# A change to a kernel

A Trainium2 kernel in Tile. Each change is traced through the code before it is run; then its result is given, and at the end why.

## The inputs

From the reference program:

~~~python
D_MODEL = 1024
BATCH = 1
SEQ = 256
DEPTH = 1
DA_HEADS = 8
DA_HEAD_DIM = 64
DA_V_DIM = 2 * DA_HEAD_DIM
DA_QK_W = DA_HEADS * 2 * DA_HEAD_DIM
DA_V_W = DA_HEADS * DA_V_DIM
Q_BLOCK = 128
DIL_PAIRS = ((128, 1), (512, 4), (2048, 16))
DIL_HEADS_PER_GROUP = 4
DIL_HEADS = DIL_HEADS_PER_GROUP * len(DIL_PAIRS)
DIL_HEAD_DIM = 64
DIL_W = DIL_HEADS * DIL_HEAD_DIM
DIL_OUT_W = DIL_HEADS_PER_GROUP * DIL_HEAD_DIM
N_BRANCH = 2
IN_COLS = 2 * DA_QK_W + DA_V_W + 3 * DIL_W + N_BRANCH * D_MODEL
ROPE_THETA = 500000.0
ROT_DIM = 16
D_FF = 2816
EPS = 1e-6
NEG = -1e30
N_META = 16
D_HY = 512
HY_GROUPS = 8
HY_SHORT = 3
HY_EMB = 33
HY_BANDS = (HY_EMB - 1) // 2
HY_FFN = 64
HY_TARGET = 1e-2
HY_DECAY_HI = 0.3
HY_DECAY_LO = 1.5
D_RG = 1024
RG_HEADS = 8
RG_HEAD_DIM = D_RG // RG_HEADS
RG_CONV = 4
RG_C = 8.0
PEER_HEADS = 8
N_KEYS = 128
N_EXPERTS = N_KEYS * N_KEYS
D_KEY = 256
D_HALF = D_KEY // 2
PEER_TOPK = 16
PEER_CHUNK = 16
D_IN = 3 * D_HY + 2 * D_RG + 2 * D_MODEL
def setup_inputs(seed=0):
    out = dict(first_inputs(seed))
    for name, value in second_inputs(seed + 1).items():
        if name != "x":
            out[name + "_2"] = value
    return out
def setup_inputs(seed=0):
    import zlib
    import numpy as np
    out = dict(_drawn_inputs(seed))
    spreads = {}
    factors = {'g_final_2': 8.287,
     'g_mix_2': 2.815,
     'b_gate_2': 7.675,
     'hy_conv_b_2': 2.895,
     'hy_b1_2': 2.889,
     'hy_freq_2': 8.0,
     'rg_gate_b_2': 27.47,
     'g_ffn_2': 30.728,
     'rg_conv_b_2': 6.03}
    for name, (base, spread) in spreads.items():
        noise = np.random.default_rng([zlib.crc32(name.encode()), seed]).standard_normal(out[name].shape)
        drawn = base * np.exp(spread * noise) if base else spread * noise
        out[name] = __import__('jax').numpy.asarray(drawn.astype(out[name].dtype))
    for name, factor in factors.items():
        out[name] = (out[name] * factor).astype(out[name].dtype)
    return out
~~~

## The kernel

This version passes the check below. Parts that the changes do not touch are left out, as marked.

~~~python
import math
from contextlib import ExitStack
from itertools import chain
import numpy as np
import concourse.bass as bass
from concourse import mybir
from concourse._compat import with_exitstack
F32 = mybir.dt.float32
F32R = mybir.dt.float32r
BF16 = mybir.dt.bfloat16
I32 = mybir.dt.int32
U32 = mybir.dt.uint32
AF = mybir.ActivationFunctionType
ALU = mybir.AluOpType
AX = mybir.AxisListType
PSUM = bass.MemoryType.PSUM
D = 1024
T = 256
META = 16
L = T + META
NFF = 22
EPS = 1e-6
NEG = -1e30
THETA = 500000.0
LAG = 4
KORD = (0, 2, 4, 6, 1, 3, 5, 7)
SWAP = list(range(8, 16)) + list(range(8)) + list(range(16, 32))
HALVES = (slice(0, 512), slice(512, 1024))
FREE_ACC, FREE_MM = ("tr", "tr", "acc", "acc"), ("tr", "tr", "mm", "mm")
DA_SCALE = 0.125
LAM_INIT = 0.8 - 0.6 * math.exp(-0.3 * 0)
TC = ((0, 91), (91, 91), (182, 90))
NF = L + 1
FC = 91
RAW, NH, NL, AHEAD = 3, 4, 4, 4
MAGIC = 12582912.0
INV2PI = float(np.float32(1.0 / (2.0 * math.pi)))
TWO_PI = 2.0 * math.pi
PI_A = float(np.float32(6.28125))
PI_B = float(np.float32(TWO_PI - 6.28125))
PI_C = float(np.float32(TWO_PI - 6.28125 - float(np.float32(TWO_PI - 6.28125))))
PRE1, PREM, PRE2, MIX, FFN = range(5)
POST1, POSTM, POST2, FINAL = range(4)
def _col_blocks(w, nk, per):
    k, c = w.shape
    a = w.reshape(nk, 128, c // (128 * per), per, 128).transpose(2, 1, 3, 0, 4)
    return a.reshape(-1, 128, 1024)
def _row_blocks(w):
    return w.reshape(-1, 128, 1024)
def _ffn_stream(w_gu, w_down):
    gu = _col_blocks(w_gu, 8, 1)
    dn = _row_blocks(w_down)
    out = []
    for j in range(NFF):
        out += [gu[j], gu[NFF + j]]
        if 0 < j < NFF - 2:
            out.append(dn[j - 1])
    out += dn[NFF - 3], dn[NFF - 2], dn[NFF - 1]
    return out
GATES_A = 2
MIX_ORDER = [(0, 0), (0, 1), (0, 2), (1, 0), (1, 1), (1, 2)]
def _stream(a):
# ... lines 63 to 65 left out
    units += [_row_blocks(va)[k] for k in KORD]
    qb, kb = _col_blocks(qa, 8, 1), _col_blocks(ka, 8, 1)
    for h in range(8):
        units += [qb[h], kb[h]]
    qb, kb = _col_blocks(qd, 8, 1), _col_blocks(kd, 8, 1)
    vb = vd.reshape(2, 4, 128, 3, 256).transpose(3, 0, 2, 1, 4).reshape(6, 128, 1024)
    gab, gbb = _col_blocks(ga, 8, 1), _col_blocks(gb, 8, 1)
    gates = [w for c in range(8) for w in (gab[c], gbb[c])]
    for n, (s, g) in enumerate(MIX_ORDER):
        units += [qb[2 * g + s], kb[2 * g + s]]
        if n == 2:
            units += list(vb) + gates[:2 * GATES_A]
# ... lines 78 to 96 left out
COLS = {}
# ... lines 98 to 100 left out
    def put(name, x):
        nonlocal n
        COLS[name] = n
        n += x.shape[1]
        parts.append(x.astype(np.float32, copy=False))
    def chan(x):
        return np.ascontiguousarray(x.reshape(-1, 128).T)
    def pad(x):
        return np.concatenate([x, np.zeros((128 - x.shape[0], x.shape[1]), np.float32)], axis=0)
# ... lines 110 to 129 left out
def _constants():
# ... lines 131 to 142 left out
    f = np.arange(NF)
    ang = 2.0 * math.pi * ((t[:, None] * f[None, :]) % (2 * L)) / (2 * L)
    fwd = np.zeros((91, 2, 3, NF), np.float32)
    dec = np.zeros((91, 3, 512), np.float32)
# ... lines 147 to 149 left out
    for i, (t0, n) in enumerate(TC):
        fwd[:n, 0, i] = np.cos(ang[t0:t0 + n])
        fwd[:n, 1, i] = np.sin(ang[t0:t0 + n])
        dec[:n, i] = decay[t0:t0 + n]
    c["dft"] = fwd
# ... lines 155 to 158 left out
    for i in range(3):
        a = ang[META:, i * FC:(i + 1) * FC].T
        ww = wf[i * FC:(i + 1) * FC, None] / (2 * L)
        inv[:, 0, i] = ww * np.cos(a)
# ... lines 163 to 167 left out
    c["zT"] = np.ascontiguousarray(z.T)
    c["iota"] = np.broadcast_to(np.arange(128, dtype=np.float32), (128, 128)).copy()
    return c
def host_layout(a):
    a = {k: np.ascontiguousarray(v) for k, v in a.items()}
    d = {}
    d["x"] = a["x"][0]
    d["pos"] = a["positions"]
    d["ws"], d["us"], d["vs"] = _stream(a)
    d["meta"] = a["meta_2"]
# ... lines 178 to 187 left out
class Stream:
    def __init__(self, nc, pool, srcs):
        self.nc, self.pool = nc, pool
        self.src = [s[i] for s in srcs for i in range(s.shape[0])]
        self.raw, self.out = {}, {}
        self.loaded = self.done = self.used = 0
        self.pool_every = 0
    def load_to(self, n):
        while self.loaded < min(n, len(self.src)):
            t = self.pool.tile([128, 1024], F32, tag="raw", name="raw", bufs=RAW)
            self.nc.sync.dma_start(t, self.src[self.loaded])
            self.raw[self.loaded] = t
            self.loaded += 1
    def split_to(self, n):
        nc = self.nc
        while self.done < min(n, len(self.src)):
# ... lines 204 to 206 left out
            h = self.pool.tile([128, 1024], F32R, tag="wh", name="wh", bufs=NH)
            lo = self.pool.tile([128, 1024], F32R, tag="wl", name="wl", bufs=NL)
# ... lines 209 to 213 left out
            self.load_to(i + 1 + RAW)
    def next(self, ahead=AHEAD):
        i = self.used
        self.used += 1
        self.split_to(i + ahead)
        return self.out.pop(i)
class Pump:
    def __init__(self):
        self.active = []
    def add(self, gen):
        self.active.append(gen)
    def step(self):
        for g in list(self.active):
            try:
                next(g)
            except StopIteration:
                self.active.remove(g)
    def drain(self):
        while self.active:
            self.step()
@with_exitstack
def body(ctx, tc, a, o, upto=99):
    nc = tc.nc
    ctx.enter_context(tc.manual_schedule())
    P0 = ctx.enter_context(tc.tile_pool(name="p0", bufs=1))
    PS = ctx.enter_context(tc.tile_pool(name="ps", bufs=1, space=PSUM))
    ws = Stream(nc, P0, [a["ws"], a["us"], a["vs"]])
    pump = Pump()
    def psum(tag):
        return PS.tile([128, 512], F32, tag=tag, name=tag, bufs={"mm": 2, "acc": 3, "od": 1, "tr": 2}[tag])
    def accs():
        return [psum("acc"), psum("acc"), psum("acc"), psum("od")]
    def cols(name, i=0, n=1):
        k = COLS[name] + i
        return col_t[:, k:k + n]
    def mm3(out, lh, ll, rh, rl, start, stop):
        nc.tensor.matmul(out, lh, rh, start=start, stop=False)
        nc.tensor.matmul(out, lh, rl, start=False, stop=False)
        nc.tensor.matmul(out, ll, rh, start=False, stop=stop)
    def gemm_w(out, w, xs, nk=8, base=0):
        h, lo = w
        for n in range(nk):
            sl = slice((base + n) * 128, (base + n + 1) * 128)
            mm3(out, h[:, sl], lo[:, sl], xs[0][n], xs[1][n], n == 0, n == nk - 1)
    def gemm_pair(outs, xs, shared=False):
        ws_ = [ws.next(), ws.next(AHEAD - 1)]
        for low in range(2):
            for n, k in enumerate(KORD):
# ... lines 262 to 270 left out
    def keep_busy(n):
        pt = psum("mm")
        for _ in range(n):
            nc.tensor.matmul(pt[:, :128], ident, ident, start=True, stop=True)
    def gemm_rows(acc, w, xh, xl, start, stop):
        h, lo = w
        for tt in range(2):
            ts_ = slice(tt * 128, tt * 128 + 128)
            for hf in range(2):
                cs = slice(hf * 512, hf * 512 + 512)
                mm3(acc[2 * tt + hf], xh[:, ts_], xl[:, ts_], h[:, cs], lo[:, cs], start, stop)
    def split(h, lo, src, eng=None):
        nc.scalar.copy(h, src)
        (eng or nc.vector).tensor_tensor(lo, src, h.bitcast(F32), op=ALU.subtract)
    xctx = ctx.enter_context(ExitStack())
    PX = xctx.enter_context(tc.tile_pool(name="px", bufs=1))
    ident = P0.tile([128, 128], F32, name="ident")
    col_t = P0.tile([128, a["cols"].shape[1]], F32, name="col_t")
    nhalf = P0.tile([128, 16], F32, name="nhalf")
    hT = P0.tile([128, 8, L], F32R, tag="hT", name="hT")
    lT = P0.tile([128, 8, L], F32R, tag="lT", name="lT")
    x = PX.tile([128, 2, D], F32, name="x")
# ... lines 293 to 300 left out
    def gain(i, pool):
        g = pool.tile([128, D], F32, tag="gain", name="gain", bufs=1)
        nc.gpsimd.dma_start(g, a["gains"][i:i + 1, :].to_broadcast([128, D]))
        return g
    xs_all = ([hT[:, k, :] for k in range(8)], [lT[:, k, :] for k in range(8)])
    xs_x = ([hT[:, k, META:L] for k in range(8)], [lT[:, k, META:L] for k in range(8)])
    def inv_root(r, s, eps):
        p, n = r.shape
        nc.gpsimd.tensor_scalar(r, s, eps, None, op0=ALU.add)
        nc.gpsimd.tensor_tensor(r, r, nhalf[:p, :n], op=ALU.pow)
    def row_sum(pool, src, p=128):
        sq = pool.tile([128, D], F32, tag="junk", name="junk", bufs=1)
        r = pool.tile([128, 1], F32, tag="rstd", name="rstd", bufs=4)
        nc.scalar.activation(sq[:p], src, AF.Square, scale=1.0 / 32.0, accum_out=r[:p])
        return r[:p]
    def finish(acc, ops):
        for n, i in ((0, 0), (0, 1), (1, 0), (1, 1), (0, 2), (0, 3), (1, 2), (1, 3)):
            (h, lo), xh, xl = ops[n]
            ts_, cs = slice(i // 2 * 128, i // 2 * 128 + 128), slice(i % 2 * 512, i % 2 * 512 + 512)
            mm3(acc[i], xh[:, ts_], xl[:, ts_], h[:, cs], lo[:, cs], False, n == 1)
    class RowNorm:
        def __init__(self, pool, src, junk, factor=1.0):
            self.src, self.sq = src, junk
            self.k, self.eps = 1.0 / (32.0 * factor), EPS / (factor * factor)
            self.ss = pool.tile([128, 2], F32, tag="ssq2", name="ssq2", bufs=4)
            self.r = pool.tile([128, 1], F32, tag="rstd", name="rstd", bufs=4)
        def half(self, hf):
            nc.scalar.activation(self.sq, self.src(hf), AF.Square, scale=self.k, accum_out=self.ss[:, hf:hf + 1])
            if hf == 0:
                nc.gpsimd.tensor_scalar(self.ss[:, :1], self.ss[:, :1], self.eps, None, op0=ALU.add)
        def root(self):
            nc.gpsimd.tensor_tensor(self.r, self.ss[:, :1], self.ss[:, 1:2], op=ALU.add)
            nc.gpsimd.tensor_tensor(self.r, self.r, nhalf[:, :1], op=ALU.pow)
            return self.r
    def close(pool, acc, g, factor, gi, tags, early=lambda n: None):
        pts = [psum(t) for t in tags]
        jk = pool.tile([128, 512], F32, tag="junk", name="junk", bufs=1)
        nx = [RowNorm(pool, lambda hf, tt=tt: x[:, tt, HALVES[hf]], jk) for tt in range(2)]
        ny = g is not None and [RowNorm(pool, lambda hf, tt=tt: acc[2 * tt + hf], jk, factor) for tt in range(2)]
        ys = [pool.tile([128, D], F32, tag="xn", name="xn", bufs=2) for tt in range(2)]
        def gained(tt):
            for hf, sl in enumerate(HALVES):
                nc.vector.tensor_tensor(ys[tt][:, sl], acc[2 * tt + hf], g[:, sl], op=ALU.mult)
        def update(tt, r):
            for sl in HALVES:
                nc.vector.scalar_tensor_tensor(x[:, tt, sl], ys[tt][:, sl], r, x[:, tt, sl], op0=ALU.mult, op1=ALU.add)
        def added(tt):
            for hf, sl in enumerate(HALVES):
                nc.vector.tensor_tensor(x[:, tt, sl], acc[2 * tt + hf], x[:, tt, sl], op=ALU.add)
        def turn(tt, r, act):
            y = ys[tt]
            nc.vector.tensor_scalar(y[:, HALVES[0]], x[:, tt, HALVES[0]], r, None, op0=ALU.mult)
            if act:
                nc.scalar.activation(y[:, HALVES[1]], x[:, tt, HALVES[1]], AF.Copy, scale=r)
            else:
                nc.vector.tensor_scalar(y[:, HALVES[1]], x[:, tt, HALVES[1]], r, None, op0=ALU.mult)
            if tt == 0:
                keep_busy(8 if acc is None else 6 if g is None else 16)
            for k in range(8):
                c = k % 2 * T + tt * 128
                nc.tensor.transpose(pts[k // 2][:, c:c + 128], y[:, k * 128:k * 128 + 128], ident)
        if g is not None:
            for hf in range(2):
                ny[0].half(hf)
            gained(0)
            update(0, ny[0].root())
            for hf in range(2):
                ny[1].half(hf)
            gained(1)
            r = ny[1].root()
        elif acc is not None:
            added(0)
        for hf in range(2):
            nx[0].half(hf)
        r0 = nx[0].root()
        if g is not None:
            update(1, r)
        elif acc is not None:
            added(1)
        nx[1].half(0)
        turn(0, r0, False)
        nx[1].half(1)
        r1 = nx[1].root()
        early(1)
        turn(1, r1, True)
        early(2)
        for k in KORD:
            c = k % 2 * T
            evac_norm(pts[k // 2][:, c:c + T], k, gi, META, T)
    def evac_norm(src, k, gi, c0, n):
        h, lo = hT[:, k, c0:c0 + n], lT[:, k, c0:c0 + n]
        g = cols("g_pre", gi * 8 + k)
        nc.scalar.activation(h, src, AF.Copy, scale=g)
        nc.vector.scalar_tensor_tensor(lo, src, g, h.bitcast(F32), op0=ALU.mult, op1=ALU.subtract)
    def norm_meta(pool, gi):
        meta = pool.tile([META, D], F32, name="meta")
        nc.gpsimd.dma_start(meta, a["meta"])
        yield
        r = row_sum(pool, meta, META)
        yield
        inv_root(r, r, EPS)
        nc.vector.tensor_scalar(meta, meta, r, None, op0=ALU.mult)
        yield
        pt = psum("tr")
        for k in range(8):
            nc.tensor.transpose(pt[:, k * META:k * META + META], meta[:, k * 128:k * 128 + 128], ident[:META, :META])
        yield
        for k in range(8):
            evac_norm(pt[:, k * META:k * META + META], k, gi, 0, META)
            if k == 3:
                yield
    def ffn(pool, gpost, gi, tags):
        acc = accs()
        hs = {}
        def down(j):
            ah, al = hs.pop(j)
            gemm_rows(acc, ws.next(), ah, al, j == 0, j == NFF - 1)
        for j in range(NFF):
            pt = psum("mm")
            if j:
                gemm_w(pt[:, :T], ws.next(), xs_x)
                gemm_w(pt[:, T:], ws.next(), xs_x)
            else:
                gemm_pair((pt[:, :T], pt[:, T:]), xs_x, True)
            s = pool.tile([128, T], F32, tag="silu", name="silu", bufs=2)
            nc.scalar.activation(s, pt[:, :T], AF.Silu)
            av = pool.tile([128, T], F32, tag="av", name="av", bufs=2)
            nc.vector.tensor_tensor(av, s, pt[:, T:], op=ALU.mult)
            ah = pool.tile([128, T], F32R, tag="ah", name="ah", bufs=3)
            al = pool.tile([128, T], F32R, tag="al", name="al", bufs=3)
            split(ah, al, av)
            hs[j] = (ah, al)
            if 0 < j < NFF - 2:
                down(j - 1)
            pump.step()
        pump.drain()
        down(NFF - 3)
        finish(acc, [(ws.next(AHEAD - n), *hs.pop(j)) for n, j in enumerate((NFF - 2, NFF - 1))])
        close(pool, acc, gpost, 0.5, gi, tags)
    def dump():
        for tt in range(2):
            nc.sync.dma_start(o[tt * 128:(tt + 1) * 128, :], x[:, tt, :])
    def range_reduce(pool, out, arg, shift, shape):
        k = pool.tile(shape, F32, tag="rr_k", name="rr_k", bufs=1)
        nc.vector.tensor_scalar(k, arg, INV2PI, shift / TWO_PI, op0=ALU.mult, op1=ALU.add)
        nc.vector.tensor_scalar(k, k, MAGIC, None, op0=ALU.add)
        nc.vector.tensor_scalar(k, k, -MAGIC, None, op0=ALU.add)
        nc.vector.scalar_tensor_tensor(out, k, -PI_A, arg, op0=ALU.mult, op1=ALU.add)
        nc.vector.scalar_tensor_tensor(out, k, -PI_B, out, op0=ALU.mult, op1=ALU.add)
        nc.vector.scalar_tensor_tensor(out, k, -PI_C, out, op0=ALU.mult, op1=ALU.add)
        if shift:
            nc.vector.tensor_scalar(out, out, shift, None, op0=ALU.add)
        nc.vector.tensor_scalar(out, out, 3.1415925, -3.1415925, op0=ALU.min, op1=ALU.max)
    mctx = ctx.enter_context(ExitStack())
    MC = mctx.enter_context(tc.tile_pool(name="mc", bufs=1))
    identb = MC.tile([128, 128], BF16, name="identb")
    masks = MC.tile([128, 3, 2, T], BF16, name="masks")
    posi = MC.tile([128, T], I32, name="posi")
    ropeC = MC.tile([128, T], F32, name="ropeC")
    ropeS = MC.tile([128, T], F32, name="ropeS")
    ones = MC.tile([64, 128], F32, name="ones")
    lprod = MC.tile([64, 2], F32, name="lprod")
    lexp = MC.tile([128, 2], F32, name="lexp")
    nlam = MC.tile([128, 1], F32, name="nlam")
    def mixer_tables(FP):
        nc.gpsimd.dma_start(identb, a["identb"])
        nc.gpsimd.dma_start(masks, a["masks"])
        nc.gpsimd.dma_start(posi, a["pos"].to_broadcast([128, T]))
        ang = FP.tile([128, T], F32, name="ang")
        nc.vector.tensor_copy(ang, posi)
        nc.vector.tensor_scalar(ang, ang, cols("inv"), None, op0=ALU.mult)
        yield
        yield
        range_reduce(FP, ropeS, ang, 0.0, [128, T])
        yield
        range_reduce(FP, ropeC, ang, math.pi / 2, [128, T])
        nc.scalar.activation(ropeS, ropeS, AF.Sin)
        nc.scalar.activation(ropeC, ropeC, AF.Sin)
        nc.vector.tensor_scalar(ropeS, ropeS, cols("sign"), None, op0=ALU.mult)
        yield
        nc.gpsimd.memset(ones, 1.0)
        nc.gpsimd.tensor_tensor(lprod, cols("lam", 0, 2)[:64], cols("lam", 2, 2)[:64], op=ALU.mult)
        yield
        lps = psum("tr")
        nc.tensor.matmul(lps[:, :2], ones, lprod, start=True, stop=True)
        yield
        nc.scalar.activation(lexp, lps[:, :2], AF.Exp)
        nc.vector.tensor_tensor(nlam, lexp[:, 1:2], lexp[:, 0:1], op=ALU.subtract)
        nc.vector.tensor_scalar(nlam, nlam, -LAM_INIT, None, op0=ALU.add)
    def first_splits(n):
        ws.pool_every = 1
        ws.split_to(n)
        ws.pool_every = 0
    with tc.tile_pool(name="ffn1", bufs=1) as FP:
        close(FP, None, None, 1.0, PRE1, FREE_ACC, first_splits)
        pump.add(mixer_tables(FP))
        ffn(FP, gain(POST1, FP), PREM, FREE_MM)
    if upto == 1:
        return dump()
    with tc.tile_pool(name="mix", bufs=1) as MP:
        va = MP.tile([128, 2, D], F32, tag="va", name="va")
        ov = MP.tile([128, 2, 8, 128], F32, name="ov")
        oaH = MP.tile([128, 8, T], F32R, name="oaH")
        oaL = MP.tile([128, 8, T], F32R, name="oaL")
        vz = MP.tile([128, 2, 12, 128], F32, name="vz")
        kdiag = [MP.tile([128, 2, T], F32, name=f"kdiag{i}") for i in range(3)]
        for t in kdiag:
            nc.gpsimd.memset(t, 0.0)
        nc.gpsimd.memset(vz, 0.0)
        kd_n = [0]
        acc = accs()
        for n, k in enumerate(KORD):
            gemm_rows(acc, ws.next(), hT[:, k, META:L], lT[:, k, META:L], n == 0, n == 7)
        for tt in range(2):
            for hf in range(2):
                sl = slice(hf * 512, hf * 512 + 512)
                if hf:
                    nc.scalar.copy(va[:, tt, sl], acc[2 * tt + hf])
                else:
                    nc.vector.tensor_copy(va[:, tt, sl], acc[2 * tt + hf])
        def qk_block(qk, i):
            pt = psum("mm")
            gemm_w(pt[:, :T], ws.next(), xs_x)
            nc.scalar.copy(qk[:, i, :], pt[:, :T])
        def qk_tile():
            return MP.tile([128, 2, T], F32, tag="qk", name="qk", bufs=3)
        def rope_pair(qk, res):
            sw = MP.tile([128, 2, T], F32, tag="sw", name="sw", bufs=2)
            kd = kdiag[kd_n[0] % 3]
            kd_n[0] += 1
            yield
            nc.vector.stream_shuffle(sw, qk, SWAP)
            yield
            nc.gpsimd.tensor_tensor(qk, qk, ropeC[:, None, :].to_broadcast([128, 2, T]), op=ALU.mult)
            nc.vector.tensor_tensor(sw, sw, ropeS[:, None, :].to_broadcast([128, 2, T]), op=ALU.mult)
            qr = MP.tile([128, T], F32, tag="qr", name="qr", bufs=2)
            nc.vector.tensor_tensor(qr, qk[:, 0], sw[:, 0], op=ALU.add)
            for c in range(2):
                ps_ = slice(c * 64, c * 64 + 64)
                nc.vector.tensor_tensor(kd[ps_, c, :], qk[ps_, 1], sw[ps_, 1], op=ALU.add)
            res.append((qr, kd))
            yield
        def scores(qr, kd, mask):
            out = []
            for qt in range(2):
                sc = psum("acc")
                if mask is not None:
                    nc.tensor.matmul(sc, identb, masks[:, mask, qt][:, None, :].to_broadcast([128, 2, T]),
                                     start=True, stop=False)
                nc.tensor.matmul(sc, qr[:, qt * 128:qt * 128 + 128], kd.rearrange("p a t -> p (a t)"),
                                 start=mask is None, stop=True)
                out.append(sc.rearrange("p (a t) -> p a t", a=2))
            return out
        def exps(sc, e, mx, nb, ls):
            for qt in range(2):
                nc.vector.tensor_reduce(mx[:, qt, :], sc[qt], axis=AX.X, op=ALU.max)
                nc.vector.tensor_scalar(nb[:, qt, :], mx[:, qt, :], -DA_SCALE, None, op0=ALU.mult)
                for c in range(2):
                    nc.scalar.activation(e[:, qt, c, :], sc[qt][:, c, :], AF.Exp, bias=nb[:, qt, c:c + 1],
                                         scale=DA_SCALE, accum_out=ls[:, qt, c:c + 1])
        def transpose4(src):
            pt = psum("tr")
            v = pt.rearrange("p (k q) -> p k q", k=2)
            for qt in range(2):
                for kc in range(2):
                    nc.tensor.transpose(v[:, kc, qt * 128:qt * 128 + 128],
                                        src[:, qt, kc * 128:kc * 128 + 128], ident)
            return v
        def diff_head(h, qk):
            res = []
            yield from rope_pair(qk, res)
            qr, kd = res[0]
            sc = scores(qr, kd, None)
            yield
            e = MP.tile([128, 2, 2, T], F32, tag="e", name="e", bufs=2)
            mx = MP.tile([128, 2, 2], F32, tag="mx", name="mx", bufs=2)
            nb = MP.tile([128, 2, 2], F32, tag="nb", name="nb", bufs=2)
            ls = MP.tile([128, 2, 2], F32, tag="ls", name="ls", bufs=2)
            exps(sc, e, mx, nb, ls)
            yield
            nc.vector.reciprocal(ls, ls)
            nc.vector.tensor_scalar(nb[:, :, 1], ls[:, :, 1], nlam, None, op0=ALU.mult)
# ... lines 583 to 589 left out
            aT = MP.tile([128, 2, T], F32, tag="aT", name="aT", bufs=2)
# ... lines 591 to 602 left out
        def subln():
            while len(heads_done) < 8:
                yield
            sq = MP.tile([128, 2, 8, 128], F32, tag="big", name="sq", bufs=1)
            ss = MP.tile([128, 2, 8], F32, name="ss")
# ... lines 608 to 617 left out
            for c in range(4):
                sl = (slice(None), c // 2, slice(4 * (c % 2), 4 * (c % 2) + 4))
                nc.gpsimd.tensor_tensor(ov[sl], ov[sl], ss[sl][:, :, None].to_broadcast([128, 4, 128]), op=ALU.mult)
                yield
            while lock[:1] != [0]:
# ... lines 623 to 644 left out
        odH = MP.tile([128, 2, T], F32R, name="odH")
        odL = MP.tile([128, 2, T], F32R, name="odL")
        dl = {}
        def dil_scores(s, g, qk):
# ... lines 649 to 654 left out
            if g == 0:
                dl[s] = (MP.tile([128, 3, 2, 2, T], F32, tag="big2", name="ed", bufs=1),
                         MP.tile([128, 3, 2, 2], F32, tag="mxd", name="mxd", bufs=2),
                         MP.tile([128, 3, 2, 2], F32, tag="nbd", name="nbd", bufs=2),
                         MP.tile([128, 3, 2, 2], F32, tag="lsd", name="lsd", bufs=2))
# ... lines 660 to 664 left out
            m = MP.tile([128, 2, 2], F32, tag="md", name="md", bufs=2)
            nc.vector.tensor_tensor(m, mx[:, 0], mx[:, 1], op=ALU.max)
            nc.vector.tensor_tensor(m, m, mx[:, 2], op=ALU.max)
            nc.vector.tensor_tensor(mx, mx, m[:, None, :, :].to_broadcast([128, 3, 2, 2]), op=ALU.subtract)
            nc.scalar.activation(mx, mx, AF.Exp, scale=DA_SCALE)
            nc.vector.tensor_tensor(ls, ls, mx, op=ALU.mult)
            nc.vector.tensor_tensor(m, ls[:, 0], ls[:, 1], op=ALU.add)
            nc.vector.tensor_tensor(m, m, ls[:, 2], op=ALU.add)
            nc.vector.reciprocal(m, m)
            nc.vector.tensor_tensor(mx, mx, m[:, None, :, :].to_broadcast([128, 3, 2, 2]), op=ALU.mult)
            for gg in range(3):
                for c in range(2):
# ... lines 677 to 686 left out
            for n in range(8):
                if 1 <= n <= 6:
                    es[n - 1] = MP.tile([128, 2, T], F32, tag="eT", name="eT", bufs=2)
# ... lines 690 to 702 left out
        def gate_blocks(c0, c1):
            if not sg:
                sg.extend(MP.tile([128, 8, T], F32, tag=t, name=f"sg_{t}") for t in ("va", "big"))
            for c in range(c0, c1):
                for i in range(2):
                    pt = psum("mm")
                    gemm_w(pt[:, :T], ws.next(), xs_x)
                    if i:
                        nc.scalar.copy(sg[i][:, c, :], pt[:, :T])
                    else:
                        nc.vector.tensor_copy(sg[i][:, c, :], pt[:, :T])
                    pump.step()
        for n, (s, g) in enumerate(MIX_ORDER):
# ... lines 716 to 721 left out
            if n == 2:
                pump.add(subln())
                for gg in range(3):
                    pt = psum("mm")
                    for kh in range(2):
                        h, lo = ws.next()
                        for tt in range(2):
                            for k in range(4):
# ... lines 730 to 746 left out
        for c in range(8):
            pt = psum("mm")
            gemm_w(pt[:, :T], ws.next(), oxs)
            nc.vector.tensor_tensor(sg[0][:, c, :], pt[:, :T], sg[0][:, c, :], op=ALU.mult)
            pump.step()
# ... lines 752 to 754 left out
        def merge_out():
            c, m = merged.pop(0)
            split(hT[:, c:c + 2, META:L], lT[:, c:c + 2, META:L], m)
        for b in range(4):
            if b % 2 == 0:
                w = ws.next()
            pt = psum("acc")
            for j in range(2):
                gemm_w(pt[:, j * T:j * T + T], w, dxs, nk=2, base=2 * (2 * (b % 2) + j))
            c = 2 * b
            m = MP.tile([128, 2, T], F32, tag="xn", name="mg", bufs=2)
# ... lines 766 to 773 left out
        for k in range(6):
            gemm_rows(acc, ws.next(), hT[:, k, META:L], lT[:, k, META:L], k == 0, False)
        finish(acc, [(ws.next(AHEAD - n), hT[:, k, META:L], lT[:, k, META:L]) for n, k in enumerate((6, 7))])
        close(MP, acc, g, 1.0, PRE2, FREE_ACC)
    mctx.close()
# ... lines 779 to 781 left out
    PH = hctx.enter_context(tc.tile_pool(name="ph", bufs=1))
    dft = PH.tile([91, 2, 3, NF], F32, name="dft")
    idft = PH.tile([91, 2, 3, T], F32, name="idft")
    spec = PH.tile([91, 2, 3, 512], F32, name="spec")
    nc.gpsimd.dma_start(dft, a["dft"])
    nc.gpsimd.dma_start(idft, a["idft"])
    cdec = PH.tile([128, 16], F32, name="cdec")
    ncd = PH.tile([128, 16], F32, name="ncd")
# ... lines 790 to 802 left out
    def filt(HP):
        decay = HP.tile([91, 3, 512], F32, name="decay")
        zT = HP.tile([33, L], F32, name="zT")
        w1 = HP.tile([33, 64], F32, name="w1")
        w2 = HP.tile([64, 64], F32, name="w2")
        w3 = HP.tile([65, 1024], F32, name="w3")
        skip = HP.tile([1, 512], F32, name="skip")
        for t, n in ((decay, "decay"), (zT, "zT"), (w1, "hy_w1"), (w2, "hy_w2"), (w3, "hy_w3"), (skip, "skip")):
            nc.gpsimd.dma_start(t, a[n])
        hd = HP.tile([65, L], F32, name="hd")
        hr = HP.tile([64, L], F32, name="hr")
        nc.gpsimd.memset(hd, 1.0)
        yield
        for n, (w, src) in enumerate(((w1, zT), (w2, hd[:64]))):
# ... lines 817 to 821 left out
            ha = HP.tile([64, L], F32, tag="ha", name="ha", bufs=1)
# ... lines 823 to 825 left out
        ks = HP.tile([91, 3, 512], F32, name="ks")
        kd = HP.tile([91, 3, 512], F32, name="kd")
        kf = HP.tile([91, 512], F32, name="kf")
        kb = HP.tile([91, 512], F32, name="kb")
# ... lines 830 to 852 left out
    with tc.tile_pool(name="ffn2", bufs=1) as FP:
        pump.add(chain(rg_decay(), norm_meta(FP, MIX), filt(FP)))
        ffn(FP, gain(POST2, FP), MIX, FREE_ACC)
    if upto == 3:
        return dump()
    with tc.tile_pool(name="b2", bufs=1) as BP:
        rxp = BP.tile([128, 8, L + 6], F32, tag="rxp", name="rxp")
        nc.gpsimd.memset(rxp, 0.0)
        xc = [BP.tile([128, 8, L], F32, name=f"xc{d}") for d in range(2)]
        rr = BP.tile([128, 8, L], F32, tag="rr", name="rr")
        ii = BP.tile([128, 8, L], F32, tag="ii", name="ii")
        aa = BP.tile([128, 8, L], F32, name="aa")
        got = {"rx": 0, "conv": 0, "hy": 0, "sig": False}
        def rg_taps(b, first):
            for d in range(2):
                out = xc[d][:, b, :]
                for j in ((0,) if first else (1, 2, 3)):
                    off = 3 - j if d == 0 else 3 + j
                    src = rxp[:, b, off:off + L]
                    w = cols("rg_w", (d * 4 + j) * 8 + b)
                    if first:
                        nc.gpsimd.tensor_scalar(out, src, w, cols("rg_b", d * 8 + b), op0=ALU.mult, op1=ALU.add)
                    else:
                        nc.vector.scalar_tensor_tensor(out, src, w, out, op0=ALU.mult, op1=ALU.add)
        def rg_conv():
            for b in range(9):
                while got["rx"] <= min(b, 7):
                    yield
                if b:
                    rg_taps(b - 1, False)
                    got["conv"] = b
                if b < 8:
                    rg_taps(b, True)
                yield
        def gate_load(d):
            gate_w = BP.tile([128, 16, 128], F32, tag="gate_w", name="gate_w")
            nc.scalar.dma_start(gate_w, a["gate_w"][:, d * 16:d * 16 + 16, :])
            return gate_w
        def gate_mm(d, gate_w, b):
            pts = []
            for g in range(2):
                pt = psum("od" if b % 2 and g else "acc")
                nc.tensor.matmul(pt[:, :L], gate_w[:, g * 8 + b, :], xc[d][:, b, :], start=True, stop=True)
                pts.append(pt)
            return pts
        def gate_out(d, pts, b):
            for g, dst in ((0, rr), (1, ii)):
                nc.scalar.activation(dst[:, b, :], pts[g][:, :L], AF.Sigmoid,
                                     bias=cols("gate_b", (d * 2 + g) * 8 + b))
        def rg_gates(d, gate_w):
            for b in range(8):
                while got["conv"] < min(b + 3, 8):
                    yield
                pts = gate_mm(d, gate_w, b)
                yield
                gate_out(d, pts, b)
# ... lines 909 to 926 left out
        def rg_scan(d, b):
            nc.vector.tensor_tensor(rr[:, b, :], rr[:, b, :], xc[d][:, b, :], op=ALU.mult)
            if d == 0:
                nc.vector.tensor_tensor_scan(xc[d][:, b, :], aa[:, b, :], rr[:, b, :], 0.0, op0=ALU.mult, op1=ALU.add)
            else:
                nc.vector.tensor_tensor_scan(xc[d][:, b, ::-1], aa[:, b, ::-1], rr[:, b, ::-1], 0.0,
                                             op0=ALU.mult, op1=ALU.add)
                nc.gpsimd.tensor_tensor(xc[0][:, b, META:], xc[0][:, b, META:], xc[1][:, b, META:], op=ALU.add)
        glg = []
        late = []
        def gate_sigmoid(b):
            t = glg[b // 8][:, b % 8, :]
            nc.scalar.activation(t, t, AF.Sigmoid, bias=cols("b_gate", b))
# ... lines 940 to 967 left out
        for b in range(8):
            if b < 2:
                pt = first[b]
            else:
                pt = psum("mm")
                ws.pool_every = 2
                gemm_w(pt[:, :L], ws.next(), xs_all)
            nc.scalar.copy(rxp[:, b, 3:3 + L], pt[:, :L])
            pump.step()
            got["rx"] = b + 1
        hyp = BP.tile([128, L + 2], F32, name="hyp0"), BP.tile([128, L + 2], F32, name="hyp1")
        for t in hyp:
            nc.gpsimd.memset(t, 0.0)
        hu = BP.tile([128, 12, L], F32, tag="hu", name="hu")
        vt = BP.tile([91, 3, 512], F32, name="vt")
        hyH = BP.tile([128, 4, T], F32R, tag="meta", name="hyH")
        hyL = BP.tile([128, 4, T], F32R, tag="gain", name="hyL")
        def hyena():
# ... lines 986 to 992 left out
            for f in range(3):
# ... lines 994 to 1001 left out
                us = BP.tile([91, 2, 512], F32, tag="junk", name="us", bufs=1)
                tmp = BP.tile([91, 2, 512], F32, tag="xn", name="tmp", bufs=2)
# ... lines 1004 to 1024 left out
        for n in range(12):
            blk = 4 + n if n < 8 else n - 8
            pt = psum("mm")
            gemm_w(pt[:, :L], ws.next(), xs_all)
            t = hyp[n % 2]
            nc.scalar.copy(t[:, 1:1 + L], pt[:, :L])
            out = hu[:, n, :]
            for j in range(3):
                w = cols("hy_w", j * 12 + blk)
                if j == 0:
                    nc.vector.tensor_scalar(out, t[:, 0:L], w, cols("hy_b", blk), op0=ALU.mult, op1=ALU.add)
                else:
                    nc.vector.scalar_tensor_tensor(out, t[:, j:j + L], w, out, op0=ALU.mult, op1=ALU.add)
            if 4 <= n < 8:
                nc.gpsimd.tensor_tensor(out, out, hu[:, n - 4, :], op=ALU.mult)
            if n == 9:
                pump.add(hyena())
            pump.step()
        for b in range(16):
            if b % 8 == 0:
                glg.append(BP.tile([128, 8, T], F32, tag="rxp" if b else "glg", name=f"glg{b // 8}"))
            pt = psum("mm")
            gemm_w(pt[:, :T], ws.next(), xs_x)
            if got["sig"]:
                nc.scalar.activation(glg[b // 8][:, b % 8, :], pt[:, :T], AF.Sigmoid, bias=cols("b_gate", b))
            else:
                nc.scalar.copy(glg[b // 8][:, b % 8, :], pt[:, :T])
                late.append(b)
            pump.step()
        while got["hy"] < 4:
            pump.step()
        ws.pool_every = 0
        while late[:1] and late[0] < 8:
            gate_sigmoid(late.pop(0))
        hxs = ([hyH[:, k, :] for k in range(4)], [hyL[:, k, :] for k in range(4)])
        th = BP.tile([128, 8, T], F32, tag="hu", name="th")
        def hy_out(i):
            pt = psum("mm")
            w = ws.next()
            for j in range(2):
                gemm_w(pt[:, j * T:j * T + T], w, hxs, nk=4, base=4 * j)
            nc.vector.tensor_tensor(th[:, 2 * i:2 * i + 2, :], pt.rearrange("p (a t) -> p a t", a=2),
                                    glg[0][:, 2 * i:2 * i + 2, :], op=ALU.mult)
        for i in range(3):
            hy_out(i)
            pump.step()
            pump.step()
        pump.drain()
        while late:
            gate_sigmoid(late.pop(0))
        yrH = BP.tile([128, 8, T], F32R, tag="rr", name="yrH")
        yrL = BP.tile([128, 8, T], F32R, tag="ii", name="yrL")
        for b in range(8):
            pt = psum("mm")
            gemm_w(pt[:, :T], ws.next(), xs_x)
            y = BP.tile([128, T], F32, tag="mg", name="yg", bufs=2)
            nc.scalar.activation(y, pt[:, :T], AF.Gelu_apprx_tanh)
            nc.vector.tensor_tensor(y, y, xc[0][:, b, META:], op=ALU.mult)
            split(yrH[:, b, :], yrL[:, b, :], y)
        hy_out(3)
        merged = []
        def merge_out():
            c, m = merged.pop(0)
            split(hT[:, c, META:L], lT[:, c, META:L], m)
        rxs = ([yrH[:, k, :] for k in range(8)], [yrL[:, k, :] for k in range(8)])
        for c in range(8):
            pt = psum("mm")
            gemm_w(pt[:, :T], ws.next(), rxs)
            m = BP.tile([128, T], F32, tag="mg", name="mg", bufs=2)
            nc.vector.tensor_tensor(m, pt[:, :T], glg[1][:, c, :], op=ALU.mult)
            nc.gpsimd.tensor_tensor(m, m, th[:, c, :], op=ALU.add)
            merged.append((c, m))
            if c:
                merge_out()
        merge_out()
        acc = accs()
        for k in range(6):
            gemm_rows(acc, ws.next(), hT[:, k, META:L], lT[:, k, META:L], k == 0, False)
        finish(acc, [(ws.next(AHEAD - n), hT[:, k, META:L], lT[:, k, META:L]) for n, k in enumerate((6, 7))])
        close(BP, acc, None, 1.0, FFN, FREE_ACC)
    hctx.close()
    if upto == 4:
        return dump()
    res = nc.dram_tensor("res", (T, D), F32, kind="Internal").ap()
    for tt in range(2):
        nc.sync.dma_start(res[tt * 128:(tt + 1) * 128, :], x[:, tt, :])
    xctx.close()
    PP = ctx.enter_context(tc.tile_pool(name="peer", bufs=1))
    DP = ctx.enter_context(tc.tile_pool(name="dp", bufs=1, space=bass.MemoryType.DRAM))
    iota = PP.tile([128, 128], F32, name="iota")
    nc.gpsimd.dma_start(iota, a["iota"])
    eT = [PP.tile([128, 3, 128], F32, name=f"eT{tt}") for tt in range(2)]
    stored = [DP.tile([128, 8 if i < 15 else 4, T], F32, name=f"act{i}") for i in range(16)]
    def experts_in(i, between=pump.step):
        pt = psum("mm")
        gemm_w(pt[:, :T], ws.next(), xs_x)
        between()
        gemm_w(pt[:, T:], ws.next(), xs_x)
        st = PP.tile([128, 2, T], F32, tag="st", name="st", bufs=2)
        last[i] = st
        nc.scalar.activation(st, pt.rearrange("p (e t) -> p e t", e=2), AF.Gelu_apprx_tanh)
        if i < 62:
            nc.scalar.dma_start(stored[i // 4][:, 2 * (i % 4):2 * (i % 4) + 2, :], st)
    last = {}
    n_in = [0]
    with tc.tile_pool(name="route", bufs=1) as RP:
        keys = RP.tile([128, 16, 128], F32, name="keys")
        nc.gpsimd.dma_start(keys, a["keys"])
        v = RP.tile([128, 2, 16, 16], F32, name="v")
        vi = RP.tile([128, 2, 16, 16], U32, name="vi")
        def top16(val, idx, src, n):
            scr = RP.tile([128, 256], F32, tag="scr", name="scr", bufs=1)
            nc.vector.max(val[:, 0:8], src)
            nc.vector.max_index(idx[:, 0:8], val[:, 0:8], src)
            nc.vector.match_replace(scr[:, :n], val[:, 0:8], src, -3.0e38)
            nc.vector.max(val[:, 8:16], scr[:, :n])
            nc.vector.max_index(idx[:, 8:16], val[:, 8:16], scr[:, :n])
        def key_scores(b, qb):
            pt = psum("acc")
            for tt in range(2):
                nc.tensor.matmul(pt[:, tt * 128:tt * 128 + 128], qb[:, tt * 128:tt * 128 + 128], keys[:, b, :],
                                 start=True, stop=True)
            yield
            for tt in range(2):
                top16(v[:, tt, b], vi[:, tt, b], pt[:, tt * 128:tt * 128 + 128], 128)
        first = [psum("mm"), psum("mm")]
        gemm_pair([pt[:, :T] for pt in first], xs_x)
        for b in range(16):
            if b < 2:
                pt = first[b]
            else:
                pt = psum("mm")
                ws.pool_every = 2
                gemm_w(pt[:, :T], ws.next(), xs_x)
            qb = RP.tile([128, T], F32, tag="qb", name="qb", bufs=2)
            nc.scalar.copy(qb, pt[:, :T])
            pump.step()
            pump.add(key_scores(b, qb))
        def route(tt):
            B4 = [128, 8, 16, 16]
            vf = RP.tile([128, 16, 16], F32, tag="vf", name="vf", bufs=1)
            nc.vector.tensor_copy(vf, vi[:, tt])
            cand = RP.tile([128, 8, 256], F32, tag="cand", name="cand")
            vv = v[:, tt].rearrange("p (h two) k -> p h two k", two=2)
            fv = vf.rearrange("p (h two) k -> p h two k", two=2)
            nc.gpsimd.tensor_tensor(cand.rearrange("p h (i j) -> p h i j", i=16),
                                    vv[:, :, 0, :, None].to_broadcast(B4),
                                    vv[:, :, 1, None, :].to_broadcast(B4), op=ALU.add)
            cs = RP.tile([128, 8, 16], F32, tag="cs", name="cs", bufs=1)
            ci = RP.tile([128, 8, 16], U32, tag="ci", name="ci", bufs=1)
            yield
            yield
            for h in range(8):
                top16(cs[:, h], ci[:, h], cand[:, h], 256)
                yield
            ee = RP.tile([128, 3, 8, 16], F32, tag="ee", name="ee", bufs=1)
            ex = RP.tile([128, 8, 16], F32, tag="ex", name="ex", bufs=1)
            nc.vector.tensor_tensor(ex, cs, cs[:, :, 0:1].to_broadcast([128, 8, 16]), op=ALU.subtract)
            nc.scalar.activation(ex, ex, AF.Exp)
            pos = RP.tile([128, 2, 8, 16], F32, tag="pos", name="pos", bufs=1)
            cf = RP.tile([128, 8, 16], F32, tag="cf", name="cf", bufs=1)
            nc.vector.tensor_copy(cf, ci)
            nc.vector.tensor_scalar(pos[:, 0], cf, 1.0 / 16.0, -7.5 / 16.0, op0=ALU.mult, op1=ALU.add)
            nc.vector.tensor_scalar(pos[:, 0], pos[:, 0], MAGIC, None, op0=ALU.add)
            nc.vector.tensor_scalar(pos[:, 0], pos[:, 0], -MAGIC, None, op0=ALU.add)
            nc.vector.scalar_tensor_tensor(pos[:, 1], pos[:, 0], -16.0, cf, op0=ALU.mult, op1=ALU.add)
            sm = RP.tile([128, 8], F32, tag="sm", name="sm", bufs=1)
            nc.vector.tensor_reduce(sm, ex, axis=AX.X, op=ALU.add)
            nc.vector.reciprocal(sm, sm)
            nc.vector.tensor_tensor(ee[:, 2], ex, sm[:, :, None].to_broadcast([128, 8, 16]), op=ALU.mult)
            yield
            for p in range(2):
                oh = RP.tile([128, 8, 16, 16], F32, tag="oh", name="oh")
                nc.vector.tensor_tensor(oh, pos[:, p, :, :, None].to_broadcast(B4),
                                        iota[:, None, None, :16].to_broadcast(B4), op=ALU.is_equal)
                yield
                nc.gpsimd.tensor_tensor(oh, oh, fv[:, :, p, None, :].to_broadcast(B4), op=ALU.mult)
                yield
                yield
                nc.vector.tensor_reduce(ee[:, p], oh, axis=AX.X, op=ALU.add)
                yield
            pt = psum("tr")
            for n in range(3):
                nc.tensor.transpose(pt[:, n * 128:n * 128 + 128], ee[:, n].rearrange("p h k -> p (h k)"), ident)
            yield
            nc.scalar.copy(eT[tt], pt[:, :384].rearrange("p (n t) -> p n t", n=3))
        def route_all():
            yield
            for tt in range(2):
                yield from route(tt)
        pump.add(route_all())
        while pump.active:
            experts_in(n_in[0])
            n_in[0] += 1
            pump.step()
        ws.pool_every = 0
    with tc.tile_pool(name="dense", bufs=1) as GP:
        gd = GP.tile([128, 128, T], F32, name="gd")
        wp = GP.tile([128, 2, 128], F32R, name="wp")
        def weights_dense():
            ohs = {}
            for t in range(T + LAG):
                if t < T:
                    tt, tl = divmod(t, 128)
                    if tl == 0:
                        split(wp[:, 0], wp[:, 1], eT[tt][:, 2])
                    o1 = GP.tile([128, 128], F32R, tag="oh1", name="oh1", bufs=5)
                    oh = GP.tile([128, 2, 128], F32R, tag="ow", name="oh2", bufs=6)
                    nc.gpsimd.tensor_scalar(o1, iota, eT[tt][:, 0, tl:tl + 1], None, op0=ALU.is_equal)
                    nc.vector.scalar_tensor_tensor(oh, iota[:, None, :].to_broadcast([128, 2, 128]),
                                                   eT[tt][:, 1, tl:tl + 1],
                                                   wp[:, :, tl:tl + 1].bitcast(F32).to_broadcast([128, 2, 128]),
                                                   op0=ALU.is_equal, op1=ALU.mult)
                    ohs[t] = (o1, oh)
                u = t - LAG
                if u >= 0:
                    if u % 2 == 0:
                        pt = psum("acc")
                    o1, oh = ohs.pop(u)
                    nc.tensor.matmul(pt[:, u % 2 * T:u % 2 * T + T], o1, oh.rearrange("p n e -> p (n e)"),
                                     start=True, stop=True)
                    if u % 2 == 1:
                        v = pt.rearrange("p (t n e) -> p n e t", t=2, n=2)
                        g = gd[:, :, u - 1:u + 1]
                        nc.scalar.copy(g, v[:, 1])
                        nc.vector.tensor_tensor(g, v[:, 0], g, op=ALU.add)
                yield
        pump.add(weights_dense())
        ws.pool_every = 4
        left = 128 - 2 * n_in[0]
        total = T + LAG
        busy = left - 4
        def paced(i):
            for _ in range(min(i + 1, busy) * total // busy - min(i, busy) * total // busy):
                pump.step()
        sv = {}
        def fetch(b):
            if b < 16:
                sv[b] = P0.tile([128, 8, T], F32, tag="lT" if b % 2 else "hT", name="sv")
                nc.gpsimd.dma_start(sv[b][:, :8 if b < 15 else 4, :], stored[b])
        order = list(range(124, 128)) + list(range(124))
        def act_split(n):
            e = order[n]
            src = last[e // 2] if e >= 124 else sv[e // 8][:, e % 8 - e % 2:e % 8 - e % 2 + 2, :]
            if e % 2 == 0:
                nc.gpsimd.tensor_tensor(src, src, gd[:, e:e + 2, :], op=ALU.mult)
            ah = GP.tile([128, T], F32R, tag="ow", name="ah", bufs=6)
            al = GP.tile([128, T], F32R, tag="ow", name="al", bufs=6)
            split(ah, al, src[:, e % 2])
            if e % 8 == 7 and e < 120:
                fetch(e // 8 + 2)
            return ah, al
        for i in range(left // 2):
            experts_in(n_in[0] + i, lambda: paced(2 * i))
            paced(2 * i + 1)
            if i == left // 2 - 2:
                pump.drain()
                ws.pool_every = 0
                nxt = [act_split(0), act_split(1)]
        fetch(0)
        fetch(1)
        acc = accs()
        for n in range(126):
            nxt.append(act_split(n + 2))
            ah, al = nxt.pop(0)
            gemm_rows(acc, ws.next(), ah, al, n == 0, False)
        gf = P0.tile([128, D], F32, tag="raw", name="gf", bufs=RAW)
        nc.scalar.dma_start(gf, a["gains"][FINAL:FINAL + 1, :].to_broadcast([128, D]))
        x2 = [P0.tile([128, D], F32, tag="raw", name="x2", bufs=RAW) for tt in range(2)]
        for tt in range(2):
            nc.scalar.dma_start(x2[tt], res[tt * 128:(tt + 1) * 128, :])
        finish(acc, [(ws.next(), *nxt[n]) for n in range(2)])
        jk = P0.tile([128, 1024], F32, tag="wh", name="jk", bufs=NH)
        ys = [P0.tile([128, D], F32, tag="wl", name="ys", bufs=NL) for tt in range(2)]
        rs = [None, None]
        def scaled(tt, hf):
            y = ys[tt][:, HALVES[hf]]
            if hf:
                nc.scalar.activation(y, y, AF.Copy, scale=rs[tt])
            else:
                nc.vector.tensor_scalar(y, y, rs[tt], None, op0=ALU.mult)
            (nc.scalar if tt and hf else nc.sync).dma_start(o[tt * 128:tt * 128 + 128, HALVES[hf]], y)
# ... lines 1307 to 1319 left out
def kernel(**inputs):
# ... lines 1321 to 1324 left out
    data = host_layout({k: np.asarray(v) for k, v in inputs.items()})
    arrays, args = {}, {}
    for name, v in data.items():
        arrays[f"in_{name}_dram"] = v
        args[name] = nc.dram_tensor(f"in_{name}_dram", v.shape, mybir.dt.from_np(v.dtype), kind="ExternalInput").ap()
    out = nc.dram_tensor("out_0_dram", (T, D), F32, kind="ExternalOutput").ap()
# ... lines 1331 to 1335 left out
~~~

## The check

Each version is built for the chip and then run in the instruction-level simulator with its race detector on. The run must end, and the outputs must be finite and agree with the reference within bounds. A version can fail by a data race, a semaphore race, a deadlock, NaN or inf, wrong values, a read of memory that it has not written, or a refusal by the build. The simulator fills memory that was never written with NaN and refuses most reads of bytes that still belong to an earlier tile. Tile gives a tile its slot at its first write; tiles of one tag take their slots in the order in which the code first writes them, while other ready work may be reordered; a deadlock over slots is found when the kernel is built.

## Change 1, to the kernel above

~~~diff
--- before.py
+++ after.py
@@ -1112,7 +1112,6 @@
     PP = ctx.enter_context(tc.tile_pool(name="peer", bufs=1))
     DP = ctx.enter_context(tc.tile_pool(name="dp", bufs=1, space=bass.MemoryType.DRAM))
     iota = PP.tile([128, 128], F32, name="iota")
-    nc.gpsimd.dma_start(iota, a["iota"])
     eT = [PP.tile([128, 3, 128], F32, name=f"eT{tt}") for tt in range(2)]
     stored = [DP.tile([128, 8 if i < 15 else 4, T], F32, name=f"act{i}") for i in range(16)]
     def experts_in(i, between=pump.step):
@@ -1130,6 +1129,7 @@
     with tc.tile_pool(name="route", bufs=1) as RP:
         keys = RP.tile([128, 16, 128], F32, name="keys")
         nc.gpsimd.dma_start(keys, a["keys"])
+        nc.gpsimd.dma_start(iota, a["iota"])
         v = RP.tile([128, 2, 16, 16], F32, name="v")
         vi = RP.tile([128, 2, 16, 16], U32, name="vi")
         def top16(val, idx, src, n):
@@ -1140,6 +1140,7 @@
             nc.vector.max(val[:, 8:16], scr[:, :n])
             nc.vector.max_index(idx[:, 8:16], val[:, 8:16], scr[:, :n])
         def key_scores(b, qb):
+            yield
             pt = psum("acc")
             for tt in range(2):
                 nc.tensor.matmul(pt[:, tt * 128:tt * 128 + 128], qb[:, tt * 128:tt * 128 + 128], keys[:, b, :],
@@ -1156,7 +1157,7 @@
                 pt = psum("mm")
                 ws.pool_every = 2
                 gemm_w(pt[:, :T], ws.next(), xs_x)
-            qb = RP.tile([128, T], F32, tag="qb", name="qb", bufs=2)
+            qb = RP.tile([128, T], F32, tag="qb", name="qb", bufs=3)
             nc.scalar.copy(qb, pt[:, :T])
             pump.step()
             pump.add(key_scores(b, qb))
~~~

### Trace

1. The diff, in order:
   - Hunk 1 removes `nc.gpsimd.dma_start(iota, a["iota"])` from its place after the `iota` tile (pool `peer`, [128,128] F32).
   - Hunk 2 puts that load after the `keys` load, in the `route` block.
   - Hunk 3 adds a `yield` at the head of `key_scores`, ahead of `psum("acc")`, its matmuls and its `top16` writes of `v[:, tt, b]` and `vi[:, tt, b]`.
   - Hunk 4 raises tag `qb` ([128,256] F32) from 2 to 3 slots.

2. The moved load. Is `iota` read before its write? The readers are the `is_equal` in `route`, reached through `route_all`, and those in `weights_dense`. Both run after the `keys` line. `experts_in` does not touch it. The queue is still gpsimd's, one place later, and Tile supplies the wait. The destination and shape are unchanged. This closes.

3. Space. One `qb` slot is 256 × 4 = 1024 bytes per partition. The `dense` block later holds `gd` at 128 × 256 × 4 = 131072 bytes. The `route` tiles, with `keys`, `cand` and `oh` at 8192 each, come to roughly 38 KiB. Growth of 1 KiB is small against that difference.

4. The slots of `qb`. Trip b runs `nc.scalar.copy(qb, ...)`, then `pump.step()`, then `pump.add(key_scores(b, qb))`. Generator b now does nothing at the step of trip b+1, issues its matmuls at trip b+2, and does `top16` at trip b+3.
   - Trip 0: qb0 in slot 0; the step is empty as far as these generators go.
   - Trip 1: qb1 in slot 1; generator 0 takes its new yield.
   - Trip 2: qb2 in slot 2, before the step that emits generator 0's matmuls.
   - Trip 3: qb3 wants slot 0, whose readers were emitted in trip 2.
   Three slots are enough. With two, trip 2's copy would have come ahead of qb0's readers, so the count matches the delay.

5. PSUM tag `acc` (3 slots). At a middle trip, 8, the active list is in order of addition: generator 5 runs `top16` and ends, generator 6 takes `psum("acc")` and multiplies, generator 7 yields. One tile is outstanding between steps, so no slot deadlock arises. Tiles that hold slots at the same time have different banks.

6. The end of the loop. Do all 16 blocks finish before `route` reads them? At trip 15's step, generator 12 runs `top16`, 13 multiplies, 14 takes the new yield. Generator 15 is then added, and after it `pump.add(route_all())`. The active order is 13, 14, 15, route_all.

7. The first pass of `while pump.active` calls `experts_in(0)`, whose default `between=pump.step` steps once; the loop body steps again.
   - Step A: 13 does `top16`; 14 multiplies; 15 takes the new yield; `route_all` takes its single leading `yield`.
   - Step B: 14 does `top16`; 15 multiplies and stops at its second yield; `route_all` enters `route(0)`.
   In step B, `route(0)` runs up to its own first yield, so it emits `nc.vector.tensor_copy(vf, vi[:, tt])` and the gpsimd add over `vv`, which is `v[:, 0]` for all 8 heads.

8. Who has written block 15 by then? Only `top16(v[:, tt, b], vi[:, tt, b], ...)` with b=15 writes `v[:, 0, 15]` and `vi[:, 0, 15]`, and it is emitted in step C, after these reads. Counting without the added yield: step A has 15's matmuls and step B has its `top16` just ahead of `route(0)`. The one leading `yield` in `route_all` covered exactly that distance, and now falls short by one.

9. Can Tile's dependency tracking put the write first? It follows accesses in traced order, so the later `top16` becomes a write after a read and waits for the readers. No edge makes the reads wait for it. No memset of `v` or `vi` is printed in `route`; both tiles hold only the blocks written by `top16`. The read therefore covers 16 index words and 16 scores per partition that nobody wrote for these tiles. They are either filler or leftovers of closed pools such as `px`. `route(1)` comes much later and finds block 15 written.

10. Which symptom is met first? `tensor_copy(vf, vi[:, 0])` is the first instruction over the unwritten bytes, and it reads them whichever filler they hold. NaN in `cand` for head 7, or wrong experts, would come only downstream. `vi` is already placed by its earlier writes, so its slot exists and the build has no cycle here. Engine operands are unchanged.

11. Weighing: the load move, the `qb` depth and the PSUM use hold. The delay of block 15 past `route(0)` is certain, since Python's generator order fixes it. The forecast is a read of unwritten or stale bytes in `vi[:, 0, 15]`, with NaN as the second possibility.

Verdict before the run: it reads memory that it has not written, or goes out of bounds (chance of passing: 3 in 100).

### Result

The version read memory that it had not written, or went out of bounds.

~~~text
RuntimeError: Attempt to read data for sbuf tensor vi_10040 (id: 1267) accessed memory that's potentially conflicting with
  - sg_va_3744 (line 705, id: 539)
  - idft_5290 (line 784, id: 701)
~~~

## Trying a fix

Steps 7 to 9 found this fault: `vi` in the message is read by `tensor_copy(vf, vi[:, tt])` before block 15's `top16` has written it. The older tiles named, `sg_va` (line 705) and `idft` (line 784), used the bytes before. The repair must give the `key_scores` generators one step more before `route_all` starts.

~~~diff
--- before.py
+++ after.py
@@ -1214,4 +1214,5 @@
             for tt in range(2):
                 yield from route(tt)
+        pump.step()
         pump.add(route_all())
         while pump.active:
~~~

The extra step runs 13's `top16`, 14's matmuls and 15's new yield. Step A then brings 15's matmuls, and step B its `top16`, just ahead of `route(0)`, since 15 was added first. `route_all` still takes 42 steps, so `n_in` stays 21 and the dense pacing is unchanged. One `acc` tile stays outstanding between steps, and three `qb` slots suffice. The remaining risk is a fault hidden behind this read, which seems small. Chance of passing: 93 in 100.

The patched version passed the check.

The run bears out the cause and the count: one more pump step ahead of `route_all` closes the read, and no second fault shows. It was not run on a chip. The patch cures the fault by order and keeps every hunk. It changes other orders too: for example, block 13's `top16` and block 14's matmuls are now emitted before `experts_in(0)` instead of inside it. The try's "must" is too strict, since the step need not come before `route_all` starts. By the code, a second leading `yield` in `route_all` would also put block 15's `top16` ahead of `route(0)`; `route_all` would then take 43 steps and `n_in` would become 22.

## Why change 1 failed

A read must come, in traced order, after the writes of all the bytes that it reads; Tile's waits follow that order and cannot turn it round. Before the change, the one leading `yield` of `route_all` and its place last in the active list gave just that order.

A chip would be harmed (not run): by the code's order the copy, and the add over `v`, take stale words for block 15, so head 7's candidates for the first 128 tokens are formed from them.

The trace in hindsight. The forecast was right. Steps 7 and 8 decided it, by counting pump steps to block 15's `top16`; step 10 named the instruction. Step 3's "roughly 38 KiB" holds: the `route` tiles sum to 38432 bytes per partition, about 37.5 KiB. The result settles step 9's doubt between filler and leftovers: the bytes had belonged to tiles of closed pools, though step 9's example `px` is not the pool of either.

To carry over. When a `yield` is added to a pumped generator, recount the steps to its last write against the steps to the first read of that result in any other generator, with the order of the active list taken into account.
